# A change to a kernel

A Trainium2 kernel in raw Bass. Each change is traced through the code before it is run; then its result is given, and at the end why.

## The inputs

From the reference program:

~~~python
D_MODEL = 1024
BATCH = 1
SEQ = 256
DEPTH = 2
CHUNK = 64
EPS = 1e-6
NEG_INF = -1e30
HEAD_DIM = 64
N_Q_HEADS = 8
N_KV_HEADS = 2
Q_WIDTH = N_Q_HEADS * HEAD_DIM
KV_WIDTH = N_KV_HEADS * HEAD_DIM
WINDOW = 128
WINDOW_CHUNKS = WINDOW // CHUNK
ROPE_THETA = 500000.0
ROT_DIM = HEAD_DIM // 4
LRU_WIDTH = D_MODEL // 2
LRU_BLOCKS = 8
LRU_BLOCK = LRU_WIDTH // LRU_BLOCKS
CONV_WIDTH = 4
LRU_C = 8.0
IN_SPLITS = (Q_WIDTH, Q_WIDTH + KV_WIDTH, Q_WIDTH + 2 * KV_WIDTH, Q_WIDTH + 2 * KV_WIDTH + LRU_WIDTH)
IN_WIDTH = Q_WIDTH + 2 * KV_WIDTH + 2 * LRU_WIDTH
MIX_WIDTH = Q_WIDTH + LRU_WIDTH
SSM_GROUP = 16
SSM_GROUPS = D_MODEL // SSM_GROUP
SSM_STATE = 64
DT_MIN = 0.001
DT_MAX = 0.1
N_GROUPS = 4
EXPERTS_PER_GROUP = 4
N_EXPERTS = N_GROUPS * EXPERTS_PER_GROUP
TOP_K = 2
D_FF_EXPERT = 512
N_AB = (DEPTH + 1) // 2
N_C = DEPTH // 2
kernel_name = "hybrid_swa_rglru_s5_hmoe_block"
~~~

The reference program's inputs, by name, type and shape:

~~~text
x: float32 [1, 256, 1024]
c: float32 [1, 1024]
positions: int32 [1, 256]
ada_w: float32 [2, 1024, 6144]
ada_b: float32 [2, 6144]
norm_mix_g: float32 [2, 1024]
norm_ffn_g: float32 [2, 1024]
ab_w_in: float32 [1, 1024, 1792]
ab_sinks: float32 [1, 8]
ab_conv_w: float32 [1, 4, 512]
ab_conv_b: float32 [1, 512]
ab_gate_a_w: float32 [1, 8, 64, 64]
ab_gate_a_b: float32 [1, 512]
ab_gate_x_w: float32 [1, 8, 64, 64]
ab_gate_x_b: float32 [1, 512]
ab_lambda: float32 [1, 512]
ab_w_out: float32 [1, 1024, 1024]
s5_a_re: float32 [1, 64, 64]
s5_a_im: float32 [1, 64, 64]
s5_log_dt: float32 [1, 64]
s5_b_re: float32 [1, 64, 64, 16]
s5_b_im: float32 [1, 64, 64, 16]
s5_c_re: float32 [1, 64, 16, 64]
s5_c_im: float32 [1, 64, 16, 64]
s5_d: float32 [1, 64, 16]
s5_glu_w: float32 [1, 1024, 2048]
s5_glu_b: float32 [1, 2048]
moe_wg: float32 [2, 1024, 4]
moe_bg: float32 [2, 4]
moe_we: float32 [2, 1024, 4, 4]
moe_be: float32 [2, 4, 4]
moe_w1: float32 [2, 16, 1024, 512]
moe_w3: float32 [2, 16, 1024, 512]
moe_w2: float32 [2, 16, 512, 1024]
final_g: float32 [1024]
~~~

## The kernel

This version passes the check below. Parts that the changes do not touch are left out, as marked.

~~~python
from contextlib import ExitStack
import concourse.bass as bass
from concourse import mybir
F32 = mybir.dt.float32
I32 = mybir.dt.int32
ALU = mybir.AluOpType
ACT = mybir.ActivationFunctionType
AX = mybir.AxisListType
P = 128
D = 1024
T = 256
NB = T // P
KD = D // P
HALF = 512
CHUNK = 64
HEAD = 64
NQ, NKV = 8, 2
ROT = HEAD // 4
RH = ROT // 2
LRU = 512
LT = LRU // P
CONV = 4
IN_W = NQ * HEAD + 2 * NKV * HEAD + 2 * LRU
NG, EPG = 4, 4
NR = NG + NG * EPG
FF = 512
KF = FF // P
EPS = 1e-6
SCALE = HEAD ** -0.5
ROPE_THETA = 500000.0
STATE, CH = 64, 16
NQT = 32
NJ = T // 2
PI = 3.14159265358979
MAGIC = 12582912.0
TWO_PI = (6.28125, 0.0019340515136718750, 1.2556659817695618e-06)
SLOTS = 6
SLOT = 4096
ASLOTS = 2
ASLOT = 2048
N_WIN, N_WOUT, N_GLU = 4, 2, 4
PER_GROUP = 3 * EPG
N_MOE = NG * PER_GROUP
ADA_BASE = N_WIN + N_WOUT + N_MOE
GLU_BASE = ADA_BASE + 2
MOE_BASE = (N_WIN + N_WOUT, GLU_BASE + N_GLU)
ORDER = [("w1", 0), ("w3", 0), ("w1", 1), ("w3", 1), ("w2", 0), ("w1", 2), ("w3", 2), ("w2", 1),
         ("w1", 3), ("w3", 3), ("w2", 2), ("w2", 3)]
AT = {key: n for n, key in enumerate(ORDER)}
A_UNITS = 12
ADA_SLOT = (4, 5, 3, "a", 4, 5, "a", 4, 5, "a", 4, 5, "a", 0, 1, 2) + (0, 1) * 4
ADA_FIRST = 4
ADA_EARLY = 16
ADA_ALL = 24
SH_M, SC_M, G_M, SH_F, SC_F, G_F = range(6)
PRIMED = dict.fromkeys(('he_ready', 'y_dve', 'heT_ready', 'y_act', 'sil_ready'), 1)
ROWS = {}
# ... lines 58 to 62 left out
N_ROWS = _at
WORK = 14848
class Chain:
    def __init__(self, eng, sem):
        self.eng, self.sem, self.n, self.off = eng, sem, 0, 0
    def link(self, ins):
        ins.then_inc(self.sem, 1)
        self.n += 1
        self.eng.wait_ge(self.sem, self.off + self.n)
    def enter(self, i, per):
        self.off, self.start, self.per = i * per, self.n, per
    def leave(self, turns):
        assert self.n - self.start == self.per, (self.n - self.start, self.per)
        self.n, self.off = self.start + self.per * turns, 0
def build(nc, a, out):
    ctx = ExitStack()
    with ctx:
        def sb(name, shape, dt=F32):
            return ctx.enter_context(nc.sbuf_tensor(name, shape, dt))
        sems = {}
        def S(name):
            if name not in sems:
                sems[name] = ctx.enter_context(nc.semaphore(name))
            return sems[name]
# ... lines 87 to 90 left out
        yg = sb("yg", [P, NG, D])
        grow = sb("grow", [P, D])
        ident = sb("ident", [P, P])
        ones = sb("ones", [P, P])
        before = sb("before", [P, P])
# ... lines 96 to 112 left out
        PS = ctx.enter_context(nc.psum_tensor("PS", [P, 8, HALF], F32))
        bank = [PS[:, i, :] for i in range(8)]
        def w3(off, *dims):
            n = 1
            for d in dims:
                n *= d
            v = work[:, off:off + n]
            if len(dims) == 1:
                return v
            names = " ".join("abcd"[:len(dims)])
            return v.rearrange(f"p ({names}) -> p {names}", **dict(zip("abcd", dims)))
# ... lines 124 to 148 left out
        PT = hT[:, 4:8, :].rearrange("p k t -> p (k t)").rearrange("p (s n) -> p s n", n=HALF)
# ... lines 150 to 157 left out
        heT = w3(o, HALF); o += HALF
        gfrow = w3(o, D); o += D
        Et = w3(o, 2, NQT * 8)
        ca_t = w3(o, 2, HALF)
# ... lines 162 to 164 left out
        MTMP = 0
        hg_lo = hT[:, :, :].rearrange("p k t -> p (k t)").rearrange("p (k n) -> p k n", n=HALF)
        hg_hi = yg[:, 2:4, :].rearrange("p a (k n) -> p (a k) n", n=HALF)
        hg = [hg_lo[:, k, :] if k < 4 else hg_hi[:, k - 4, :] for k in range(KD)]
        pickT = grow[:, :].rearrange("p (e t) -> p e t", t=T)
        acc = [bank[4 + m] for m in range(4)]
        strips = pickW[:, :, :, :].rearrange("p b e n -> p (b e n)")[:, 0:T]
# ... lines 172 to 183 left out
        member = rt[:, 140:172]
        mx2, oh2 = rt[:, 172:180], rt[:, 180:212]
        prio = rt[:, 212:216]
        exp_g, exp_2 = rt[:, 216:224], rt[:, 224:232]
        gsum, e2nd, wt1, wt2 = (rt[:, o_:o_ + NB] for o_ in (232, 234, 236, 238))
        gt = rt[:, 240:248].rearrange("p (b e) -> p b e", b=NB)
        o = T0
        G1 = w3(o, 2, KD, P); o += 2 * KD * P
        G0 = w3(o, 2, KD, P); o += 2 * KD * P
        H1 = w3(o, 2, KD, P); o += 2 * KD * P
        K0 = w3(o, KD, P); o += KD * P
        H0 = w3(o, 2, KD, P)
        E2 = w3(o, 2, NQT, 16)
        E1 = w3(o + 2 * NQT * 16, 2, NQT, 8)
        Ew = w3(o + 3 * NQT * 16, 5, NQT)
        Bl = w3(o, 2, NQT, CH)
        s5i = w3(o + 2 * NQT * CH, 3, P); o += 2 * KD * P
        assert o == WORK
        s5r = yg[:, 2:4, :].rearrange("p a (r n) -> p (a r) n", n=P)
        bt1 = stage.rearrange("p (q c) -> p q c", c=CH)
        bt2 = rtmp.rearrange("p (q c) -> p q c", c=CH)
        Cn = yg[:, 2:4, :].rearrange("p v (k n) -> p v k n", n=P)
        o = 0
        pr = w3(o, 4, HALF); o += 4 * HALF
        gg = w3(o, 2, HALF); o += 2 * HALF
        q_a = w3(o, 4, HALF); o += 4 * HALF
        diagD = w3(o, 2, P); o += 2 * P
        assert o <= T0, o
        qq = [q_a, xhat[:, :, :].rearrange("p b (h n) -> p (b h) n", n=HALF)]
        rot = ring[:, 4:6, :].rearrange("p s (k v n) -> p (s k) v n", v=2, n=HALF)
        rot_d = nc.dram_tensor("rot_tables", [P, KD, 2, HALF], F32).ap()
        actT = yg[:, 2:4, :].rearrange("p a (k t) -> p (a k) t", t=T)
        glub = yg[0:4, 0, 0:HALF]
        arow1 = yg[:, 1, 0:HALF]
        fing = hT[:, 0:4, :].rearrange("p k t -> p (k t)")
        TABLES = ((2, 0, 0, 6), (2, 0, 1, 7), (2, 1, 0, 4), (2, 1, 1, 5),
                  (1, 0, 0, 0), (1, 1, 0, 1), (0, 0, 0, 2), (0, 1, 0, 0),
                  (1, 0, 1, 4), (1, 1, 1, 5), (0, 0, 1, 7), (0, 1, 1, 4))
        K0_BANK = (3, 6)
        GLU_PAIRS = ((0, 0), (0, 1), (1, 0), (1, 1))
        GLU_BANK = ((6, 0), (1, 2), (3, 7), (4, 5))
        BATCHES = ((0, ADA_FIRST), (ADA_FIRST, ADA_EARLY), (ADA_EARLY, ADA_ALL))
        arows = (arow0, arow0, arow1)
        def halves(tab):
            return [tab[u * 64:u * 64 + 64].rearrange("p k (q g c) -> p (k q) g c", g=2, c=CH)[:, :, u, :]
                    for u in range(2)]
        def col(name, k):
            at, n = ROWS[name]
            return cols[:, at + k:at + k + 1]
        def unit_dst(n):
            return ring[:, n % SLOTS, :]
        def ada_unit(u):
            if ADA_SLOT[u] == "a":
                return aslot
            return u3(ADA_SLOT[u])
        ada_turn = lambda u: 16 * (ADA_SLOT[:u].count(ADA_SLOT[u]) + 1)
        def loaded(eng, n, i=None):
            v = 16 * (n // SLOTS + 1)
            if n >= MOE_BASE[1] and (n - ADA_BASE) % SLOTS < 2:
                v -= 16
            eng.wait_ge(S(f"loaded{n % SLOTS}"), v if i is None else v + i * (16 * PER_GROUP // SLOTS))
        def u3(n, c=HALF):
            return ring[:, n % SLOTS, :].rearrange("p (k c) -> p k c", c=c)
        ada_v = a["ada_w"].rearrange("l (k p) n -> l p k n", p=P)
        w1_v = a["moe_w1"].rearrange("l e (k p) f -> l p e k f", p=P)
        w3_v = a["moe_w3"].rearrange("l e (k p) f -> l p e k f", p=P)
        w2_v = a["moe_w2"].rearrange("l e (k p) n -> l p e k n", p=P)
        moe_v = {"w1": w1_v, "w3": w3_v, "w2": w2_v}
        MAXG = NG - 1
        def moe_src(L, w, e):
            return moe_v[w][L, :, e, :, :]
        block = ctx.enter_context(nc.Block())
        @block.sync
        def _(sp_):
            reader = {0: ("q_ps", 2), 1: ("xr_ps", 1), 2: ("gate_ps", 1), 3: ("gate_ps", 2), 4: ("m_ps", 3),
                      5: ("m_ps", 4)}
            reader.update({ADA_BASE + j: ("ada_used", ADA_ALL - 1 + j) for j in range(2)})
            reader.update({GLU_BASE + j: ("glu_ps", 4 * (j // 2) + 3 + j % 2) for j in range(N_GLU)})
            signal = {"w1": "a_ps", "w3": "b_ps", "w2": "y_ps"}
            def free_slot(n):
                m = n - SLOTS
                if m < 0:
                    return
                if m in reader:
                    sp_.wait_ge(S(reader[m][0]), reader[m][1])
                else:
                    L = int(m >= MOE_BASE[1])
                    w, e = ORDER[(m - MOE_BASE[L]) % PER_GROUP]
                    sp_.wait_ge(S(signal[w]), 16 * L + EPG * ((m - MOE_BASE[L]) // PER_GROUP) + e + 1)
            def send(n, src, c, width):
                free_slot(n)
                sp_.dma_start(u3(n, c)[:, :, 0:width], src).then_inc(S(f"loaded{n % SLOTS}"), 16)
            def send_expert(L, j, group):
                w, e = ORDER[j]
                sp_.dma_start(u3(MOE_BASE[L] + j, D if w == "w2" else FF), moe_src(L, w, group * EPG + e)).then_inc(
                    S(f"loaded{(MOE_BASE[L] + j) % SLOTS}"), 16)
            def send_ada(u):
                earlier = [m for m in range(u) if ADA_SLOT[m] == ADA_SLOT[u]]
                if earlier:
                    sp_.wait_ge(S("ada_used"), earlier[-1] + 1)
                c0 = u % A_UNITS * HALF
                sp_.dma_start(ada_unit(u), ada_v[u // A_UNITS, :, :, c0:c0 + HALF]).then_inc(
                    S(f"ada_slot_{ADA_SLOT[u]}"), 16)
# ... lines 287 to 356 left out
        def _(pool):
# ... lines 358 to 432 left out
            for tab, c0 in ((G1, 3), (G0, 5)):
                for w, (s1, s2, op) in enumerate(((0, 1, ALU.subtract), (1, 0, ALU.add))):
                    g.tensor_tensor(bt1[:, :, :], Bl[:, s1, :, :], cb(c0), ALU.mult)
                    ch.link(g.tensor_tensor(bt2[:, :, :], Bl[:, s2, :, :], cb(c0 + 1), ALU.mult))
                    for u, dst in enumerate(halves(tab[:, w])):
                        pr_ = slice(u * 64, u * 64 + 64)
                        ch.link(g.tensor_tensor(dst, bt1[pr_, :, :], bt2[pr_, :, :], op))
            pool.sem_inc(S("b_tables"), 1)
            over_row(0)
# ... lines 442 to 494 left out
        def _(act):
            s = nc.scalar
            for name in ('heT_ready', 'y_act', 'sil_ready'):
                act.sem_inc(S(name), PRIMED[name])
            ch = Chain(act, S("act_order"))
            act.dma_start(crow, a["c"][0].rearrange("(k p) -> k p", p=P)).then_inc(S("c_in"), 16)
            act.dma_start(x[:, :, :], a["x"][0].rearrange("(b p) n -> p b n", p=P)).then_inc(S("x_in"), 16)
            names = {"mix0": a["norm_mix_g"][0:1], "ffn0": a["norm_ffn_g"][0:1],
                     "mix1": a["norm_mix_g"][1:2], "ffn1": a["norm_ffn_g"][1:2],
                     "conv_b": a["ab_conv_b"], "ga_b": a["ab_gate_a_b"], "gx_b": a["ab_gate_x_b"],
                     "lam": a["ab_lambda"]}
            for name, (at, n) in ROWS.items():
                dst = rows[at:at + n, :]
                if name == "s5d":
                    src = a["s5_d"][0].rearrange("(k g) c -> k (g c)", k=KD)
                elif name == "conv_w":
                    src = a["ab_conv_w"][0].rearrange("j (k p) -> (j k) p", p=P)
                else:
                    src = names[name][0].rearrange("(k p) -> k p", p=P)
                act.dma_start(dst, src).then_inc(S("rows_in"), 16)
            for L in range(2):
                act.dma_start(brow[:, L, :], a["ada_b"][L].rearrange("(r p) -> r p", p=P)).then_inc(S("rows_in"), 16)
            act.wait_ge(S("c_ps"), 1)
            ch.link(s.activation(condc[:, :], bank[2][:, 0:KD], ACT.Silu))
            act.wait_ge(S("pool_order"), 1)
            s.activation(condz[:, :, 32], condc[:, :], ACT.Copy).then_inc(S("cond_ready"), 1)
            def norm(n):
                if n == 0:
                    act.wait_ge(S("x_in"), 16)
                else:
                    act.wait_ge(S("x_new"), n)
                s.activation(xhat[:, 0, :], x[:, 0, :], ACT.Square, accum_out=stat[:, 0:1]).then_inc(S("ss_act"), 1)
                act.wait_ge(S("var_ready"), n + 1)
                s.activation(stat[:, 4:6], stat[:, 2:4], ACT.Sqrt).then_inc(S("std_ready"), 1)
            def modulate(n):
                L, sec = n // 2, (SH_M if n % 2 == 0 else SH_F)
                act.wait_ge(S("modA_ready"), n + 1)
                for k in (0, 1, 4, 5):
                    act.wait_ge(S("xT_ps"), 4 * n + k // 2 + 1)
                    s.activation(hT[:, k, :], bank[k // 2][:, (k % 2) * T:(k % 2 + 1) * T], ACT.Identity, scale=modA[:, n, k:k + 1],
                                 bias=mod[:, L, sec, k:k + 1]).then_inc(S("hT_act"), 1)
            def gate_row(n):
                act.wait_ge(S("grow_ps"), n + 1)
                at, row = (4, grow) if n % 2 == 0 else (2, gfrow)
                s.activation(row[:, 0:HALF], bank[at], ACT.Copy)
                s.activation(row[:, HALF:], bank[at + 1], ACT.Copy).then_inc(S("grow_ready"), 1)
            norm(0)
            act.wait_ge(S("c_ps"), 2)
            ch.link(s.activation(cols[:, :], bank[4][:, 0:N_ROWS], ACT.Copy))
            s.activation(adab[:, :, :], bank[5][:, 0:12 * KD].rearrange("p (l n) -> p l n", l=2), ACT.Copy).then_inc(
                S("cols_ready"), 1)
            def rows_out(i):
                act.wait_ge(S("ada_used"), BATCHES[i][1])
                s.activation(arows[i], bank[7], ACT.Copy).then_inc(S("ada_rows"), 1)
            rows_out(0)
            R = s5r
            act.wait_ge(S("s5_in"), 16 * 3)
            s.activation(R[0:NQT, 2, 0:2], s5i[0:NQT, 2, 0:2], ACT.Exp).then_inc(S("s5_act"), 1)
            modulate(0)
            act.wait_ge(S("rope_arg"), 1)
            ch.link(s.activation(sp[:, 1, :], sp[:, 0, :], ACT.Exp))
            ch.link(s.activation(sp[:, 1, :], sp[:, 1, :], ACT.Ln, bias=1.0))
            s.activation(sp[:, 1, :], sp[:, 1, :], ACT.Copy).then_inc(S("sp_ln"), 1)
            act.wait_ge(S("rope_arg"), 2)
            s.activation(rope[:, 4:6, :], rope[:, 2:4, :], ACT.Sin).then_inc(S("rope_ready"), 1)
            act.wait_ge(S("s5_th"), 1)
            s.activation(R[0:NQT, 8:10, :], R[0:NQT, 10:12, :], ACT.Sin)
            s.activation(R[0:NQT, 7, :], R[0:NQT, 5, :], ACT.Exp).then_inc(S("s5_act"), 1)
            for b in range(NB):
                act.wait_ge(S("q_ps"), b + 1)
                s.activation(qkv[:, b, 0:HALF], bank[4 + b], ACT.Copy).then_inc(S("q_evac"), 1)
            act.wait_ge(S("xr_ps"), 1)
            s.activation(xr[:, 0:2, :], bank[0].rearrange("p (j t) -> p j t", j=2), ACT.Copy)
            act.wait_ge(S("xr_ps"), 2)
            s.activation(xr[:, 2:4, :], bank[1].rearrange("p (j t) -> p j t", j=2), ACT.Copy).then_inc(S("xr_ready"), 1)
            act.wait_ge(S("gate_ps"), 2)
            s.activation(gate[:, :, :], PS[:, 2:4, :].rearrange("p b (j t) -> p (b j) t", j=2),
                         ACT.Gelu_apprx_tanh).then_inc(S("gate_ready"), 1)
            act.wait_ge(S("q_ps"), 3)
            s.activation(qT[:, :, :], PS[:, 4:6, :].rearrange("p b (j t) -> p (b j) t", j=2), ACT.Copy).then_inc(
                S("qT_ready"), 1)
            for b in range(NB):
                act.wait_ge(S("s_less_m"), b + 1)
                if b == 0:
# ... lines 579 to 619 left out
            def table_evac(lo, hi):
                for n_ in range(lo, hi):
                    act.wait_ge(S("tab_ps"), n_ + 1)
                    src, w, hf, at = TABLES[n_]
                    blk = bank[at]
                    if n_ < 4:
                        act.wait_ge(S("h1_zero"), 1)
                        for u in range(2):
                            pr_ = slice(u * 64, u * 64 + 64)
                            dst = H1[pr_, w, hf * 4:hf * 4 + 4, :].rearrange("p k (q g c) -> p (k q) g c", g=2, c=CH)[:, :, u, :]
                            src = blk[pr_, :].rearrange("p (k g c) -> p k g c", g=2, c=CH)[:, :, u, :]
                            last = s.activation(dst, src, ACT.Copy, scale=-1.0 if w else 1.0)
                    else:
                        last = s.activation((G0, G1)[src][:, w, hf * 4:hf * 4 + 4, :], blk.rearrange("p (k n) -> p k n", n=P),
# ... lines 634 to 649 left out
                def hg_evac(k):
                    return s.activation(hg[k], bank[0], ACT.Identity, scale=modA[:, n, k:k + 1],
                                        bias=mod[:, L, SH_F, k:k + 1])
# ... lines 653 to 655 left out
                    def silu(e):
                        act.wait_ge(S("a_ps"), e0 + e + 1)
                        s.activation(he[:, e % 2, :], bank[0], ACT.Silu).then_inc(S("sil_ready"), 1)
                    def he_t(e):
                        act.wait_ge(S("heT_ps"), e0 + e + 1)
                        s.activation(heT[:, :], bank[2], ACT.Copy).then_inc(S("heT_ready"), 1)
                    def y_out(e):
                        act.wait_ge(S("y_ps"), e0 + e + 1)
                        s.activation(yg[:, e % 2, 0:HALF], bank[2], ACT.Copy).then_inc(S("y_act"), 1)
# ... lines 665 to 685 left out
                    for k in range(0, KD, 2):
                        act.wait_ge(pe_did, k + 1)
                        hg_evac(k).then_inc(did, 1)
                    act.wait_ge(pe_did, KD + 1)
                    s.activation(pt(0), bank[2], ACT.Copy).then_inc(did, 1)
                    for e in range(EPG):
                        act.wait_ge(S(f"over_used{L}"), SLOTS + 3 * e + 1)
                        s.activation(he[:, 0, :], bank[0], ACT.Silu).then_inc(did, 1)
                        act.wait_ge(pe_did, KD + 1 + e + 1)
                        s.activation(heT[:, :], bank[2], ACT.Copy).then_inc(did, 1)
                        act.wait_ge(S(f"over_used{L}"), SLOTS + 3 * e + 3)
                        s.activation(yg[:, 0, 0:HALF], bank[2], ACT.Copy).then_inc(did, 1)
            ffn(0)
            def k0_evac(half):
                act.wait_ge(S("k0_ps"), half + 1)
                for q4 in range(4):
                    pp = slice(32 * q4, 32 * q4 + 32)
                    last = s.activation(K0[pp, 4 * half:4 * half + 4, 32 * q4:32 * q4 + 32],
                                        bank[K0_BANK[half]][pp, 0:4 * 32].rearrange("p (k c) -> p k c", c=32), ACT.Copy)
                last.then_inc(S("k0_evac"), 1)
            s.activation(warm, ones[:, 0:1], ACT.Sqrt)
            k0_evac(0)
            table_evac(4, 7)
            norm(2)
            table_evac(7, 10)
            modulate(2)
            table_evac(10, 12)
            k0_evac(1)
            s.dma_start(glub, a["s5_glu_b"][0].rearrange("(r n) -> r n", r=4)).then_inc(S("glub_in"), 16)
            def diagonal(k):
                if k >= 2:
                    act.wait_ge(S("y5_ps"), k - 1)
                s.activation(diagD[:, k % 2, :], ident[:, :], ACT.Copy, scale=col("s5d", k)).then_inc(
                    S("diag_ready"), 1)
            act.wait_ge(S("h0_ready"), 1)
            diagonal(0)
            diagonal(1)
            for k in range(KD):
                act.wait_ge(S("y5_ps"), k + 1)
                s.activation(actT[:, k, :].rearrange("p (j l) -> p l j", l=2),
                             bank[4 + k % 2][:, 0:T].rearrange("p (l j) -> p l j", l=2),
                             ACT.Gelu_apprx_tanh).then_inc(S("act_ready"), 1)
                if k + 2 < KD:
                    diagonal(k + 2)
                if k == KD - 2:
                    rows_out(2)
            for m, (h, b) in enumerate(GLU_PAIRS):
                act.wait_ge(S("glu_ps"), 2 * m + 2)
                s.activation(q_a[:, m, :], bank[GLU_BANK[m][1]], ACT.Sigmoid).then_inc(S("glu_sig"), 1)
                if m == 0:
                    gate_row(2)
            ffn(1)
            s.activation(warm, ones[:, 0:1], ACT.Sqrt)
            act.wait_ge(S("x_new"), 4)
            act.dma_start(fing, a["final_g"].rearrange("(o n) -> o n", o=1).to_broadcast([P, D])).then_inc(S("fg_in"), 16)
            norm(4)
        @block.vector
        def _(dve):
            v = nc.vector
            for name in ('he_ready', 'y_dve'):
                dve.sem_inc(S(name), PRIMED[name])
            ch = Chain(dve, S("dve_order"))
            link = ch.link
            def reduce_angle(src, turns, lo, hi):
                link(v.tensor_scalar(turns, src, 1.0 / (2 * PI), MAGIC, ALU.mult, ALU.add))
                link(v.tensor_scalar(turns, turns, -MAGIC, None, ALU.add))
                link(v.scalar_tensor_tensor(hi, turns, -TWO_PI[0], src, ALU.mult, ALU.add))
                link(v.scalar_tensor_tensor(hi, turns, -TWO_PI[1], hi, ALU.mult, ALU.add))
                link(v.scalar_tensor_tensor(hi, turns, -TWO_PI[2], hi, ALU.mult, ALU.add))
                link(v.tensor_scalar(hi, hi, 3.1415925, -3.1415925, ALU.min, ALU.max))
                link(v.scalar_tensor_tensor(lo, hi, -1.0, hi, ALU.mult, ALU.max))
            dve.wait_ge(S("ident_ready"), 1)
            link(v.tensor_tensor(sel, ident[:, 0:32], ident[:, 32:64], ALU.add))
            link(v.tensor_tensor(sel, sel, ident[:, 64:96], ALU.add))
            link(v.tensor_tensor(sel, sel, ident[:, 96:P], ALU.add))
            def norm(n):
                if n == 0:
                    dve.wait_ge(S("x_in"), 16)
                link(v.tensor_tensor_reduce(out=xhat[:, 1, :], in0=x[:, 1, :], in1=x[:, 1, :], scale=1.0, scalar=0.0,
                                            op0=ALU.mult, op1=ALU.add, accum_out=stat[:, 1:2]))
                dve.wait_ge(S("ss_act"), n + 1)
                v.tensor_scalar(stat[:, 2:4], stat[:, 0:2], 1.0 / D, EPS, ALU.mult, ALU.add).then_inc(S("var_ready"), 1)
                dve.wait_ge(S("std_ready"), n + 1)
                link(v.reciprocal(stat[:, 6:8], stat[:, 4:6]))
                for b in range(NB):
                    last = v.tensor_scalar(xhat[:, b, :], x[:, b, :], stat[:, 6 + b:7 + b], None, ALU.mult)
                    if n < 4:
                        last.then_inc(S("xhat_ready"), 1)
                    else:
                        link(last)
            norm(0)
            dve.wait_ge(S("cols_ready"), 1)
            def mod_evac(i):
                lo, hi = BATCHES[i]
                dve.wait_ge(S("ada_cols_ps"), i + 1)
                src = bank[6 if i == 0 else 7][:, 0:4 * (hi - lo)]
                units = lambda ap: ap.rearrange("p (u c) -> p u c", c=4)
                v.tensor_tensor(units(mod[:, :, :, :].rearrange("p l s k -> p (l s k)")[:, 4 * lo:4 * hi]),
                                src.rearrange("p (c u) -> p u c", c=4),
                                units(adab[:, :, :].rearrange("p l n -> p (l n)")[:, 4 * lo:4 * hi]),
                                ALU.add).then_inc(S("mod_cols"), 1)
                dve.wait_ge(S("mod_cols"), i + 1)
            def mod_scale(n):
                L, sec = n // 2, (SC_M if n % 2 == 0 else SC_F)
                at = ROWS[("mix0", "ffn0", "mix1", "ffn1")[n]][0]
                v.scalar_tensor_tensor(modA[:, n, :], mod[:, L, sec, :], 1.0, cols[:, at:at + KD],
                                       ALU.add, ALU.mult).then_inc(S("modA_ready"), 1)
                dve.wait_ge(S("modA_ready"), n + 1)
            def modulate(n):
                L, sec = n // 2, (SH_M if n % 2 == 0 else SH_F)
                for k in (2, 3, 6, 7):
                    dve.wait_ge(S("xT_ps"), 4 * n + k // 2 + 1)
                    v.tensor_scalar(hT[:, k, :], bank[k // 2][:, (k % 2) * T:(k % 2 + 1) * T], modA[:, n, k:k + 1],
                                    mod[:, L, sec, k:k + 1], ALU.mult, ALU.add).then_inc(S("hT_dve"), 1)
            mod_evac(0)
            mod_scale(0)
            modulate(0)
            at, n = ROWS["lam"]
            lam = cols[:, at:at + n]
            link(v.scalar_tensor_tensor(sp[:, 2, :], lam, -1.0, lam, ALU.mult, ALU.max))
            v.tensor_scalar(sp[:, 0, :], sp[:, 2, :], -1.0, None, ALU.mult).then_inc(S("rope_arg"), 1)
# ... lines 807 to 816 left out
            R = s5r
# ... lines 818 to 827 left out
            dve.wait_ge(S("s5_th"), 1)
            row = lambda r: R[q, r, :]
            tt = lambda d, s1, s2, op: v.tensor_tensor(row(d), s1, s2, op)
            tt(14, a_re, a_re, ALU.mult)
            link(tt(15, a_im, a_im, ALU.mult))
            link(tt(14, row(14), row(15), ALU.add))
            link(v.reciprocal(row(14), row(14)))
            dve.wait_ge(S("sp_ln"), 1)
            link(v.tensor_tensor(sp[:, 1, :], sp[:, 1, :], sp[:, 3, :], ALU.add))
            v.tensor_scalar(sp[:, 2, :], sp[:, 1, :], 8.0, None, ALU.mult)
            v.tensor_scalar(sp[:, 3, :], sp[:, 1, :], -8.0, None, ALU.mult).then_inc(S("sp_ready"), 1)
            dve.wait_ge(S("s5_act"), 2)
            tt(4, row(7), row(7), ALU.mult)
            tt(13, row(7), row(9), ALU.mult)
            link(tt(12, row(7), row(8), ALU.mult))
            link(v.tensor_scalar(row(3), row(12), -1.0, None, ALU.add))
            tt(15, row(3), a_re, ALU.mult)
            tt(2, row(13), a_im, ALU.mult)
            tt(0, row(13), a_re, ALU.mult)
            link(tt(1, row(3), a_im, ALU.mult))
            tt(15, row(15), row(2), ALU.add)
            link(tt(0, row(0), row(1), ALU.subtract))
            tt(10, row(15), row(14), ALU.mult)
            link(tt(11, row(0), row(14), ALU.mult))
            tt(15, row(12), row(10), ALU.mult)
            tt(2, row(13), row(11), ALU.mult)
            tt(0, row(12), row(11), ALU.mult)
            link(tt(1, row(13), row(10), ALU.mult))
            tt(5, row(15), row(2), ALU.subtract)
            tt(6, row(0), row(1), ALU.add).then_inc(S("s5_rows"), 1)
            dve.wait_ge(S("kv_ps"), 1)
            link(v.tensor_copy(qkv[:, :, HALF:768], bank[6].rearrange("p (b n) -> p b n", b=NB)))
# ... lines 860 to 951 left out
            def residual(n, waits, psum):
                dve.wait_ge(S("grow_ready"), n + 1)
                tmp = xhat[:, 0, :].rearrange("p (h n) -> p h n", h=2)
                for b in range(NB):
                    for h in range(2):
                        dve.wait_ge(S(waits), (2 * b + h + 1) + 4 * (n // 2))
                        gr = grow[:, h * HALF:(h + 1) * HALF]
                        link(v.tensor_tensor(tmp[:, h, :], psum(b, h), gr, ALU.mult))
                        last = v.tensor_tensor(x[:, b, h * HALF:(h + 1) * HALF], x[:, b, h * HALF:(h + 1) * HALF],
                                               tmp[:, h, :], ALU.add)
                return last
            residual(0, "m_ps", lambda b, h: bank[2 * b + h]).then_inc(S("x_new"), 1)
            dve.wait_ge(S("x_new"), 1)
            def ffn(L):
# ... lines 966 to 1022 left out
                def slots(k9):
                    link(v.tensor_scalar(slotv[:, 64:P], slot_no[:, 64:P], k9[:, 8:9], None, ALU.add))
                def picks(k9):
                    for b in range(NB):
                        for e in range(EPG):
                            last = v.tensor_scalar(pick[:, b, e, :], slotv, k9[:, b * EPG + e:b * EPG + e + 1], None,
                                                   ALU.is_equal)
                    last.then_inc(S("pick_ready"), 1)
                def weighted(k9, sem="weight_ready"):
                    for b in range(NB):
                        for e in range(EPG):
                            last = v.tensor_scalar(pickW[:, b, e, :], slotv, k9[:, b * EPG + e:b * EPG + e + 1],
                                                   gt[:, b, e:e + 1], ALU.is_equal, ALU.mult)
                    last.then_inc(S(sem), 1)
# ... lines 1037 to 1039 left out
                def hg_evac(k):
                    return v.tensor_scalar(hg[k], bank[1], modA[:, n, k:k + 1], mod[:, L, SH_F, k:k + 1], ALU.mult, ALU.add)
# ... lines 1042 to 1045 left out
                    def gated(e):
                        dve.wait_ge(S("sil_ready"), 1 + e0 + e + 1)
                        dve.wait_ge(S("b_ps"), e0 + e + 1)
                        v.tensor_tensor(he[:, e % 2, :], he[:, e % 2, :], bank[1], ALU.mult).then_inc(S("he_ready"), 1)
                    def y_out(e):
                        dve.wait_ge(S("y_ps"), e0 + e + 1)
                        v.tensor_copy(yg[:, e % 2, HALF:], bank[3]).then_inc(S("y_dve"), 1)
# ... lines 1053 to 1090 left out
                for b in range(NB):
                    for h in range(2):
                        link(v.tensor_tensor(tmp[:, h, :], acc[2 * b + h], gfrow[:, h * HALF:(h + 1) * HALF], ALU.mult))
                        last = v.tensor_tensor(x[:, b, h * HALF:(h + 1) * HALF], x[:, b, h * HALF:(h + 1) * HALF],
                                               tmp[:, h, :], ALU.add)
# ... lines 1096 to 1131 left out
            for m, (h, b) in enumerate(GLU_PAIRS):
                dve.wait_ge(S("glu_sig"), m + 1)
                link(v.tensor_tensor(q_a[:, m, :], q_a[:, m, :], bank[GLU_BANK[m][0]], ALU.mult))
                dve.wait_ge(S("grow_ready"), 3)
                link(v.tensor_tensor(q_a[:, m, :], q_a[:, m, :], grow[:, h * HALF:(h + 1) * HALF], ALU.mult))
                last = v.tensor_tensor(x[:, b, h * HALF:(h + 1) * HALF], x[:, b, h * HALF:(h + 1) * HALF], q_a[:, m, :],
                                       ALU.add)
# ... lines 1139 to 1146 left out
        def _(pe):
            mm = nc.tensor.matmul
            PE_ONLY = bass.OrderedEngineSet([pe.engine])
            def tr(dst, src, n=P):
                return nc.tensor.transpose(dst, src, ident[0:n, 0:n])
            def bcol(ap, n=P):
                return ap.to_broadcast([ap.shape[0], n])
# ... lines 1154 to 1157 left out
            pe.wait_ge(S("pool_order"), 4)
            pe.wait_ge(S("cond_ready"), 1)
            pe.wait_ge(S("dve_order"), 3)
            def ada(lo, hi):
                for u in range(lo, hi):
                    pe.wait_ge(S(f"ada_slot_{ADA_SLOT[u]}"), ada_turn(u))
                    if u == ADA_FIRST:
                        pe.wait_ge(S("ada_rows"), 1)
                    if u == ADA_EARLY:
                        pe.wait_ge(S("tab_evac"), 11)
                    r = u % ADA_EARLY
                    first, final = [u == b[0] for b in BATCHES], [u == b[1] - 1 for b in BATCHES]
                    for k in range(KD):
                        j = k % 4
                        last = mm(bank[7][32 * j:32 * j + 32, :], condz[:, k, 32 - r:64 - r], ada_unit(u)[:, k, :],
                                  start=any(first) and k < 4, stop=any(final) and k >= 4)
                    last.then_inc(S("ada_used"), 1)
            def ada_cols(i):
                pe.wait_ge(S("ada_rows"), i + 1)
                lo, hi = BATCHES[i]
                n, r = hi - lo, lo % ADA_EARLY
                for c4 in range(4):
                    last = mm(bank[6 if i == 0 else 7][:, c4 * n:(c4 + 1) * n], arows[i][:, c4 * P:(c4 + 1) * P],
                              sel[:, r:r + n], start=True, stop=True)
                last.then_inc(S("ada_cols_ps"), 1)
            def turn_x(n):
                for b in range(NB):
                    pe.wait_ge(S("xhat_ready"), 2 * n + b + 1)
                    for c in range(4):
                        for kk in range(2):
                            last = tr(bank[c][:, kk * T + b * P:kk * T + (b + 1) * P],
                                      xhat[:, b, (2 * c + kk) * P:(2 * c + kk + 1) * P])
                        if b == NB - 1:
                            last.then_inc(S("xT_ps"), 1)
            def hT_ready(n):
                pe.wait_ge(S("hT_act"), 4 * n + 4)
                pe.wait_ge(S("hT_dve"), 4 * n + 4)
            def gate_row(n):
                L, sec = n // 2, (G_M if n % 2 == 0 else G_F)
                pe.wait_ge(S("mod_cols"), (2, 2, 3, 3)[n])
                at = 4 if n % 2 == 0 else 2
                for k in range(KD):
                    last = mm(bank[at + k // 4][:, (k % 4) * P:(k % 4 + 1) * P], bcol(mod[:, L, sec, k:k + 1]),
                              ident[:, :], start=True, stop=True)
                last.then_inc(S("grow_ps"), 1)
            ada(0, 2)
            turn_x(0)
            ada(2, ADA_FIRST)
            pe.wait_ge(S("rows_in"), 16 * (len(ROWS) + 2))
            tr(bank[4][:, 0:N_ROWS], rows, N_ROWS)
            tr(bank[5][:, 0:6 * KD], brow[:, 0, :], 6 * KD)
            tr(bank[5][:, 6 * KD:12 * KD], brow[:, 1, :], 6 * KD).then_inc(S("c_ps"), 1)
            ada_cols(0)
            hT_ready(0)
            loaded(pe, 0)
            for b in range(NB):
                for k in range(KD):
                    last = mm(bank[4 + b], hT[:, k, b * P:(b + 1) * P], u3(0)[:, k, :], start=k == 0, stop=k == KD - 1)
                last.then_inc(S("q_ps"), 1)
            loaded(pe, 1)
            for b in range(NB):
                for k in range(KD):
                    last = mm(bank[6][:, b * 256:(b + 1) * 256], hT[:, k, b * P:(b + 1) * P], u3(1)[:, k, 0:256],
                              start=k == 0, stop=k == KD - 1)
            last.then_inc(S("kv_ps"), 1)
            ada(4, 6)
            def feature_tile(dst, w):
                for k in range(KD):
                    last = mm(dst, w[:, k, :], hT[:, k, :], start=k == 0, stop=k == KD - 1)
                return last
            for j in range(LT):
                at = 768 + j * P
                if j == 2:
                    loaded(pe, 2)
                w = u3(at // HALF)[:, :, at % HALF:at % HALF + P]
                last = feature_tile(bank[j // 2][:, (j % 2) * T:(j % 2 + 1) * T], w)
                if j % 2:
                    last.then_inc(S("xr_ps"), 1)
                    ada(6 + j // 2, 7 + j // 2)
            for j in range(LT):
                at = 1280 + j * P
                if j == 2:
                    loaded(pe, 3)
                w = u3(at // HALF)[:, :, at % HALF:at % HALF + P]
                last = feature_tile(bank[2 + j // 2][:, (j % 2) * T:(j % 2 + 1) * T], w)
                if j % 2:
# ... lines 1244 to 1267 left out
            for b in range(NB):
                n_k = P * (b + 1)
                for i in range(4):
                    for r in range(2):
                        h = 2 * i + r
                        if b == 0:
                            dst = PS[:, r, i * P:(i + 1) * P]
                        else:
                            dst = PS[:, (4, 2)[r] + i // 2, (i % 2) * T:(i % 2 + 1) * T]
                        pp = slice(64 * r, 64 * r + 64)
                        last = mm(dst, qT[pp, i, b * P:(b + 1) * P], kT[pp, h // 4, 0:n_k], start=True, stop=True)
                last.then_inc(S("s_ps"), 1)
            ada(10, 12)
# ... lines 1281 to 1283 left out
            def turn_p(f):
                b, part = pieces[f]
                pe.wait_ge(S("p_ready"), b + 1)
                pe.wait_ge(S("s_less_m"), b + 1)
                if f >= 2:
                    pe.wait_ge(S("pT_ready"), f - 1)
                pp = P0 if b == 0 else P1
                for m, (hh, kb) in enumerate(part):
                    last = tr(bank[6 if f % 2 == 0 else 0][:, m * P:(m + 1) * P], pp[:, hh, kb * P:(kb + 1) * P])
                last.then_inc(S("pT_ps"), 1)
            def weigh(f):
                b, part = pieces[f]
                pe.wait_ge(S("pT_ready"), f + 1)
                for m, (hh, kb) in enumerate(part):
                    r, i = hh // 4, hh % 4
                    h = 2 * i + r
                    at = (NQ + NKV) * HEAD + (h // 4) * HEAD
                    last = mm(bank[(1, 4)[b]][64 * r:64 * r + 64, i * P:(i + 1) * P], qkv[:, kb, at:at + HEAD],
                              PT[:, f % 2, m * P:(m + 1) * P], start=kb == 0, stop=kb == b)
                last.then_inc(S("pv_done"), 1)
# ... lines 1304 to 1330 left out
            def turn_tables(lo, hi):
                for n_ in range(lo, hi):
                    src, w, hf, at = TABLES[n_]
                    if n_ == 0:
                        pe.wait_ge(S("cn_in"), 64)
# ... lines 1336 to 1341 left out
                    for kk in range(4):
                        last = tr(bank[at][:, kk * P:(kk + 1) * P], (G0, G1, Cn)[src][:, w, hf * 4 + kk, :])
                    last.then_inc(S("tab_ps"), 1)
            turn_tables(0, 4)
            pe.wait_ge(S("x_new"), 1)
            def product_up(dst, e, w, narrow, block_in=None):
                for k in range(KD):
                    if block_in is not None:
                        block_in(k)
                    if narrow:
                        for u in range(2):
                            last = mm(dst[64 * u:64 * u + 64, 0:256], hg[k][:, e * P:e * P + 64],
                                      w[:, k, 256 * u:256 * u + 256], start=k == 0, stop=k == KD - 1)
                    else:
                        last = mm(dst, hg[k][:, e * P:(e + 1) * P], w[:, k, :], start=k == 0, stop=k == KD - 1)
                return last
            def turn_he(src, narrow):
                for c4 in range(2 if narrow else 4):
                    last = tr(bank[2][:, c4 * P:(c4 + 1) * P], src[:, c4 * P:(c4 + 1) * P])
                return last
            def product_down(w, narrow):
                steps = [(h, c4) for h in range(2) for c4 in range(KF)]
                if narrow:
                    steps = [(h, c4) for c4 in range(KF) for h in range(2)]
                for h, c4 in steps:
                    at = (c4 % 2) * P + (c4 // 2) * 64 if narrow else c4 * P
                    dst = bank[2 + h][64 * h:64 * h + 64, :] if narrow else bank[2 + h]
                    last = mm(dst, heT[:, at:at + (64 if narrow else P)], w[:, c4, h * HALF:(h + 1) * HALF],
                              start=c4 == 0, stop=c4 == KF - 1)
                return last
            def gather_block(k, narrow):
                n_s = 64 if narrow else P
                for b in range(NB):
                    last = mm(bank[k % 2].rearrange("p (e n) -> p e n", n=P)[:, :, 0:n_s], xhat[:, b, k * P:(k + 1) * P],
                              pick[:, b, :, 0:n_s], start=b == 0, stop=b == NB - 1)
                return last
            def turn_weights():
                for e in range(EPG):
                    for b in range(NB):
                        last = tr(bank[2 + e // 2][:, (e % 2) * T + b * P:(e % 2) * T + (b + 1) * P], pickW[:, b, e, :])
                return last
            def scatter(e, at, narrow):
                for b in range(NB):
                    for h in range(2):
                        pp = slice(64 * h, 64 * h + 64) if narrow else slice(0, P)
                        last = mm(acc[2 * b + h], pickT[pp, e, b * P:(b + 1) * P], yg[pp, at, h * HALF:(h + 1) * HALF],
                                  start=False, stop=False)
                return last
            def ffn(L):
# ... lines 1391 to 1396 left out
                for k in range(KD):
                    pe.wait_ge(S(("hT_act", "hT_dve")[k // 2 % 2]), 4 * n + k // 4 * 2 + k % 2 + 1)
                    j = k % 4
                    at = (L * KD + k) * NR
                    last = mm(bank[6][32 * j:32 * j + 32, 0:T], wr_f[:, at:at + 32], hT[:, k, :], start=k < 4, stop=k >= 4)
                last.then_inc(S("strip_ps"), 1)
                gate_row(n)
# ... lines 1404 to 1408 left out
                def open_acc(m):
                    mm(acc[m], bcol(before[0:1, 0:1]), condz[0:1, :, :].rearrange("p k n -> p (k n)"), start=True, stop=False)
# ... lines 1411 to 1425 left out
                    def gather(narrow):
                        pe.wait_ge(S("pick_ready"), 5 * L + i + 1)
                        pe.wait_ge(S("sil_ready"), 1 + e0)
                        pe.wait_ge(S("he_ready"), 1 + e0)
                        for k in range(KD):
                            if k >= 2:
                                pe.wait_ge(S(("hg_act", "hg_dve")[k % 2]), 4 * gi + k // 2)
                            gather_block(k, narrow).then_inc(S("gathered"), 1)
                    def weights():
                        pe.wait_ge(S("weight_ready"), gi + 1)
                        pe.wait_ge(S("grow_ready"), 2 * L + 2)
                        pe.wait_ge(S("y_act"), 1 + e0)
                        pe.wait_ge(S("y_dve"), 1 + e0)
                        turn_weights().then_inc(S("pt_ps"), 1)
                    def up(e, narrow):
                        def hg_in(k):
                            if k == 0:
                                pe.wait_ge(S("hg_act"), 4 * gi + 4)
                            if k % 2:
                                pe.wait_ge(S("hg_dve"), 4 * gi + k // 2 + 1)
                        for w, sem, last_reader, bk in (("w1", "a_ps", "sil_ready", 0), ("w3", "b_ps", "he_ready", 1)):
                            j = AT[(w, e)]
                            loaded(pe, n0 + j, i)
                            if e >= 1:
                                pe.wait_ge(S(last_reader), 1 + e0 + e)
                            product_up(bank[bk], e, u3(n0 + j), narrow, hg_in if e == 0 and bk == 0 else None).then_inc(S(sem), 1)
                    def spread(e, narrow):
                        pe.wait_ge(S("y_act"), 1 + e0 + e + 1)
                        pe.wait_ge(S("y_dve"), 1 + e0 + e + 1)
                        scatter(e, e % 2, narrow)
# ... lines 1456 to 1470 left out
                    def group(narrow):
                        gather(narrow)
                        up(0, narrow)
                        weights()
                        up(1, narrow)
                        down(0, narrow)
                        up(2, narrow)
                        down(1, narrow)
                        up(3, narrow)
                        down(2, narrow)
                        down(3, narrow)
                        spread(3, narrow)
# ... lines 1483 to 1524 left out
                def aside():
                    with nc.body(f"wide{L}", parent=head, valid_engines=PE_ONLY):
                        group(False)
                        nc.br(f"group_end{L}", engines=PE_ONLY)
                    with nc.body(f"over{L}", parent=exit_, valid_engines=PE_ONLY):
                        overflow()
                        nc.br(f"no_over{L}", engines=PE_ONLY)
                return aside
            aside0 = ffn(0)
            def k0_half(half):
                for k in range(4 * half, 4 * half + 4):
                    for w in range(2):
                        for q4 in range(4):
                            cc = slice(32 * q4, 32 * q4 + 32)
                            last = mm(bank[K0_BANK[half]][cc, (k % 4) * 32:(k % 4 + 1) * 32], G1[:, w, k, cc], H1[:, w, k, cc],
                                      start=w == 0, stop=w == 1)
                last.then_inc(S("k0_ps"), 1)
            pe.wait_ge(S("b_tables"), 1)
            k0_half(0)
            turn_tables(4, 8)
            pe.wait_ge(S("x_new"), 2)
            k0_half(1)
            turn_tables(8, 11)
            pe.wait_ge(S("tab_evac"), 8)
            pe.wait_ge(S("k0_evac"), 1)
            turn_x(2)
            turn_tables(11, 12)
            hT_ready(2)
            def states(k):
                if k:
                    pe.wait_ge(S("s_used"), k)
                if k == 4:
                    pe.wait_ge(S("tab_evac"), 12)
                for w in range(2):
                    for l, tab in enumerate((G0, G1)):
                        for q4 in range(4):
                            pp = slice(32 * q4, 32 * q4 + 32)
                            last = mm(bank[q4][:, w * NJ:(w + 1) * NJ], tab[pp, w, k, :], hT[pp, k, l::2],
                                      start=l == 0, stop=l == 1)
                last.then_inc(S("s5_ps"), 1)
            def outputs(k):
                m = k % 2
                dst = bank[4 + m]
                pe.wait_ge(S("diag_ready"), k + 1)
                if k >= 2:
                    pe.wait_ge(S("act_ready"), k - 1)
                else:
                    pe.wait_ge(S("tab_evac"), 12)
                    pe.wait_ge(S("k0_evac"), 2)
                mm(dst[:, 0:T], diagD[:, m, :], hT[:, k, :].rearrange("p (j l) -> p l j", l=2), start=True, stop=False)
                mm(dst[:, 0:NJ], K0[:, k, :], hT[:, k, 0::2], start=False, stop=False)
                pe.wait_ge(S("q_ready"), k + 1)
                for w in range(4):
                    for l, tab in ((1, H1), (0, H0)):
                        n = NJ - 1 + l
                        for q4 in range(4):
                            cc = slice(32 * q4, 32 * q4 + 32)
                            last = mm(dst[cc, NJ:T] if l else dst[cc, 1:NJ], tab[:, w // 2, k, cc],
                                      qq[m][:, w, q4 * NJ:q4 * NJ + n], start=False, stop=w == 3 and l == 0)
                last.then_inc(S("y5_ps"), 1)
            def glu_bias(m, part):
                r = GLU_PAIRS[m][0] + 2 * part
                mm(bank[GLU_BANK[m][part]], bcol(ident[0:4, r:r + 1]), glub, start=True, stop=False)
            def glu_blocks(m, part, lo, hi):
                h, b = GLU_PAIRS[m]
                n = GLU_BASE + 2 * h + part
                loaded(pe, n)
                for k in range(lo, hi):
                    last = mm(bank[GLU_BANK[m][part]], actT[:, k, b * P:(b + 1) * P], u3(n)[:, k, :], start=False,
                              stop=k == KD - 1)
                if hi == KD:
                    last.then_inc(S("glu_ps"), 1)
            pe.wait_ge(S("h0_ready"), 1)
            states(0)
            for k in range(KD):
                if k + 1 < KD:
                    states(k + 1)
                ada(ADA_EARLY + k, ADA_EARLY + k + 1)
                if k == 2:
                    pe.wait_ge(S("glub_in"), 16)
                    glu_bias(0, 0)
                if k >= 2:
                    pe.wait_ge(S("act_ready"), k)
                    glu_blocks(0, 0, 0 if k == 2 else k - 1, k)
                if k == KD - 1:
                    pe.wait_ge(S("s_used"), KD)
                    glu_bias(0, 1)
                    glu_blocks(0, 1, 0, 3)
                outputs(k)
            glu_blocks(0, 1, 3, KD - 1)
            ada_cols(2)
            pe.wait_ge(S("act_ready"), KD)
            glu_blocks(0, 0, KD - 1, KD)
            glu_blocks(0, 1, KD - 1, KD)
            gate_row(2)
            for m in range(1, 4):
                if m == 3:
                    pe.wait_ge(S("grow_ready"), 3)
                for part in range(2):
                    glu_bias(m, part)
                    glu_blocks(m, part, 0, KD)
            pe.wait_ge(S("x_new"), 3)
            aside1 = ffn(1)
            done = nc.cur_bb
            nc.br("pe_end", engines=PE_ONLY)
            aside0()
            aside1()
            nc.switch_bb("pe_end", parent=done)
_OUT = (1, T, D)
def kernel(**inputs):
    import numpy as np
    import concourse.bacc as bacc
    from concourse.bass_utils import run_bass_kernel_spmd
    nc = bacc.Bacc("TRN2", target_bir_lowering=False, num_devices=1)
    arrays, a = {}, {}
    for name, value in inputs.items():
        value = np.ascontiguousarray(value)
        arrays[f"in_{name}"] = value
        a[name] = nc.dram_tensor(f"in_{name}", value.shape, mybir.dt.from_np(value.dtype), kind="ExternalInput").ap()
    out = nc.dram_tensor("out", _OUT, F32, kind="ExternalOutput").ap()
    build(nc, a, out)
    r = run_bass_kernel_spmd(nc, [arrays], core_ids=[0])
    return r.results[0]["out"]
~~~

## The check

Each version is built for the chip and then run in the instruction-level simulator with its race detector on. The run must end, and the outputs must be finite and agree with the reference within bounds. A version can fail by a data race, a semaphore race, a deadlock, NaN or inf, wrong values, a read of memory that it has not written, or a refusal by the build. The simulator fills memory that was never written with NaN and refuses most reads of bytes that still belong to an earlier tile.

## Change 1, to the kernel above

~~~diff
--- before.py
+++ after.py
@@ -221,7 +221,7 @@
                   (1, 0, 1, 4), (1, 1, 1, 5), (0, 0, 1, 7), (0, 1, 1, 4))
         K0_BANK = (3, 6)
         GLU_PAIRS = ((0, 0), (0, 1), (1, 0), (1, 1))
-        GLU_BANK = ((6, 0), (1, 2), (3, 7), (4, 5))
+        GLU_BANK = ((6, 5), (0, 1), (7, 4), (2, 3))
         BATCHES = ((0, ADA_FIRST), (ADA_FIRST, ADA_EARLY), (ADA_EARLY, ADA_ALL))
         arows = (arow0, arow0, arow1)
         def halves(tab):
@@ -535,7 +535,7 @@
                                  bias=mod[:, L, sec, k:k + 1]).then_inc(S("hT_act"), 1)
             def gate_row(n):
                 act.wait_ge(S("grow_ps"), n + 1)
-                at, row = (4, grow) if n % 2 == 0 else (2, gfrow)
+                at, row = 4 if n == 0 else 2, grow if n % 2 == 0 else gfrow
                 s.activation(row[:, 0:HALF], bank[at], ACT.Copy)
                 s.activation(row[:, HALF:], bank[at + 1], ACT.Copy).then_inc(S("grow_ready"), 1)
             norm(0)
@@ -723,7 +723,7 @@
             for k in range(KD):
                 act.wait_ge(S("y5_ps"), k + 1)
                 s.activation(actT[:, k, :].rearrange("p (j l) -> p l j", l=2),
-                             bank[4 + k % 2][:, 0:T].rearrange("p (l j) -> p l j", l=2),
+                             bank[4][:, 0:T].rearrange("p (l j) -> p l j", l=2),
                              ACT.Gelu_apprx_tanh).then_inc(S("act_ready"), 1)
                 if k + 2 < KD:
                     diagonal(k + 2)
@@ -1195,7 +1195,7 @@
             def gate_row(n):
                 L, sec = n // 2, (G_M if n % 2 == 0 else G_F)
                 pe.wait_ge(S("mod_cols"), (2, 2, 3, 3)[n])
-                at = 4 if n % 2 == 0 else 2
+                at = 4 if n == 0 else 2
                 for k in range(KD):
                     last = mm(bank[at + k // 4][:, (k % 4) * P:(k % 4 + 1) * P], bcol(mod[:, L, sec, k:k + 1]),
                               ident[:, :], start=True, stop=True)
@@ -1564,10 +1564,10 @@
                 last.then_inc(S("s5_ps"), 1)
             def outputs(k):
                 m = k % 2
-                dst = bank[4 + m]
+                dst = bank[4]
                 pe.wait_ge(S("diag_ready"), k + 1)
-                if k >= 2:
-                    pe.wait_ge(S("act_ready"), k - 1)
+                if k:
+                    pe.wait_ge(S("act_ready"), k)
                 else:
                     pe.wait_ge(S("tab_evac"), 12)
                     pe.wait_ge(S("k0_evac"), 2)
@@ -1603,24 +1603,27 @@
                 if k == 2:
                     pe.wait_ge(S("glub_in"), 16)
                     glu_bias(0, 0)
+                    glu_bias(0, 1)
                 if k >= 2:
                     pe.wait_ge(S("act_ready"), k)
-                    glu_blocks(0, 0, 0 if k == 2 else k - 1, k)
+                    for part in range(2):
+                        glu_blocks(0, part, 0 if k == 2 else k - 1, k)
                 if k == KD - 1:
                     pe.wait_ge(S("s_used"), KD)
-                    glu_bias(0, 1)
-                    glu_blocks(0, 1, 0, 3)
+                    glu_bias(1, 0)
+                    glu_blocks(1, 0, 0, 3)
                 outputs(k)
-            glu_blocks(0, 1, 3, KD - 1)
+            glu_blocks(1, 0, 3, KD - 1)
             ada_cols(2)
             pe.wait_ge(S("act_ready"), KD)
-            glu_blocks(0, 0, KD - 1, KD)
-            glu_blocks(0, 1, KD - 1, KD)
+            for part in range(2):
+                glu_blocks(0, part, KD - 1, KD)
+            glu_blocks(1, 0, KD - 1, KD)
             gate_row(2)
             for m in range(1, 4):
                 if m == 3:
                     pe.wait_ge(S("grow_ready"), 3)
-                for part in range(2):
+                for part in range(1 if m == 1 else 0, 2):
                     glu_bias(m, part)
                     glu_blocks(m, part, 0, KD)
             pe.wait_ge(S("x_new"), 3)
~~~

### Trace

**Step 1. Hunks in order.**
- `GLU_BANK` becomes `((6, 5), (0, 1), (7, 4), (2, 3))`, the banks of the four GLU pairs.
- ACT `gate_row`: `at` is 4 only for n = 0; n = 2 reads banks 2 and 3. The row choice is unchanged.
- ACT gelu loop: reads `bank[4][:, 0:T]` for every k instead of alternating banks 4 and 5.
- PE `gate_row`: the same bank choice.
- PE `outputs`: `dst = bank[4]`, and the wait is `act_ready >= k` for k >= 1.
- PE k loop: `glu_bias(0, 1)` and the blocks of pair 0 part 1 begin at k = 2. At k = 7 pair 1 part 0 (bank 0) begins.
- PE tail: pair 0's two parts finish, then pair 1 part 0, then `gate_row(2)`. The m = 1 loop runs part 1 only.

**Step 2. Is one output bank reused safely?** `outputs(0)` waits `tab_evac` 12 and `k0_evac` 2. TABLES puts bank 4 at entries 2, 8 and 11, so all are evacuated by then. `outputs(1)` now waits `act_ready` 1, which ACT's gelu 0 increments after reading bank 4. `outputs(4)` waits 4, met by gelu 3; `outputs(7)` waits 7, met by gelu 6. The wait stands before the diagonal matmul, whose `start=True` clears the whole bank. ACT's gelu k waits `y5_ps` k + 1, incremented by the last matmul of `outputs(k)`, and the Trainium skill's TensorE page says matmuls complete in program order. Writer and reader alternate.

**Step 3. Can that tighter alternation deadlock?** `outputs(k)` needs `diag_ready` k + 1. ACT issues `diagonal(k)` in its trip k - 2, after gelu k - 2, so for k = 1 it is before the loop and for k = 7 it is in trip 5. `diagonal(k)` itself waits `y5_ps >= k - 1`, already met. ACT trip 6 sets `act_ready` 7 and only then calls `rows_out(2)`, which waits `ada_used` 24. PE reaches `ada(23, 24)` in its k = 7 trip before waiting `act_ready` 7. After `rows_out(2)` ACT waits `y5_ps` 8, from `outputs(7)`, which needs only `act_ready` 7. No cycle among the printed lines. The DVE lines giving `q_ready` and `s_used` are left out; the PE still issues `states(k + 1)` before `outputs(k)`.

**Step 4. Is bank 5 free from k = 2 onward?** `glu_bias(0, 1)` opens bank 5 with `start=True`. Its users in TABLES are entries 3 and 9, both covered by `tab_evac` 12 in `outputs(0)`, which precedes k = 2 on the queue. The old odd outputs are gone, and ACT's gelu no longer reads bank 5. No printed PE line writes bank 5 until the group closes, so no other start clears its bits. Bank 6 was K0_BANK[1], covered by `k0_evac` 2.

**Step 5. Bias operand and weight readiness.** `glub_in` 16 is waited just before `glu_bias(0, 0)`, so part 1's bias also has its row: r = 0 + 2 = 2, inside `ident[0:4, ...]`. `glu_blocks(0, 1, ...)` uses unit n = 56 + 1 = 57, slot 57 % 6 = 3, and waits `loaded3 >= 16 * (9 + 1)` = 160. Slot 3 holds units 3, 9, ..., 57: ten loads, 160. The count agrees. This wait moves from k = 7 to k = 2, so the question is whether unit 57 is sent without needing later PE work. `free_slot(57)` looks at unit 51, a layer 0 expert, finished before this. The order of sends in the sync body is left out. Sending 57 behind an ada unit that waits on a later `ada_used` would matter, but no printed line shows that. It stays an unknown.

**Step 6. Do the split ranges cover each k once?** Pair 0, both parts: k = 2 covers 0 and 1, k = 3 covers 2, k = 5 covers 4, k = 7 covers 6; the tail covers 7. Pair 1 part 0: 0 to 2, then 3 to 6, then 7. In the loop `act_ready >= k` covers `actT` up to k - 1; blocks 3 to 6 follow `act_ready` 7, and block 7 follows `act_ready` 8. Pair 1 is (h, b) = (0, 1), so part 0 uses unit 56 with the second token block. Every range closes.

**Step 7. Does `glu_ps` keep its meaning?** Increments come with `hi == KD`: pair 0 part 0 gives 1, pair 0 part 1 gives 2, pair 1 part 0 gives 3, pair 1 part 1 gives 4, then 5 to 8. ACT waits 2m + 2, so its sigmoid of pair 0 at bank 5 follows both parts, and pair 1 follows 4. The sync reader table wants 3 for unit 56, 4 for 57, 7 for 58 and 8 for 59. The last read of 56 is pair 1 part 0, count 3. Slot reuse stays guarded.

**Step 8. Banks 0 to 3 after the states.** `glu_bias(1, 0)` writes bank 0 after `s_used >= KD`, in the k = 7 trip, where no `states` follows. Bank 1 (pair 1 part 1) and banks 2 and 3 (`gate_row(2)`) come later on the same queue, under that same wait. ACT's `gate_row(2)` waits `grow_ps` 3 and reads 2 and 3, matching the PE. PE pair 3 writes 2 and 3 after `grow_ready` 3, which follows ACT's second copy; the Trainium skill's PSUM page gives ScalarE a strict FIFO, and the first copy precedes it. ACT reaches that gate row after pair 0's sigmoid, whose `glu_ps` 2 precedes `gate_row(2)` on the PE. No mutual wait.

**Step 9. Bank 7 for pair 2.** The ada group closes at u = 23; ACT copies bank 7 and raises `ada_rows` 3; `ada_cols(2)` waits that and rewrites bank 7. DVE's `mod_evac(2)` reads it and raises `mod_cols` 3, which PE `gate_row(2)` waits. Pair 2 follows, so bank 7 is free. Bank 4, pair 2 part 1, follows `act_ready` 8, ACT's last gelu read.

**Step 10. Cross-engine bank overlap in the tail.** ACT on bank 5 and DVE on bank 6 (pair 0) meet the PE on banks 0, 2, 3, 1, 7, 4; ACT on 2 and 3 meets the PE on 1, 7, 4. DVE's bank 0 product waits `glu_sig` 2, after both parts of pair 1. No bank is rewritten within the four pairs. `ffn(1)` begins after `x_new` 3; its increment in the GLU tail is left out, but the DVE reads to be drained remain those of pairs 0 to 3.

**Step 11. Weighing.** No printed line fails. The riskiest new access is the PE's reuse of bank 4 at each k, closed by `pe.wait_ge(S("act_ready"), k)`. The remaining doubt is the unseen send position of unit 57, which could only produce a hang. The forecast is a pass.

Verdict before the run: it passes the check (chance of passing: 90 in 100).

### Result

The version passed the check. It also gave the right result on a Trainium2 chip.

## Why change 1 passed

A near version failed with a data race:

~~~text
PsumBankConflict: PSUM bank conflict (core 0): PE WRITE(PS) and the earlier Activation READ(PS) both use PSUM bank 4, partitions 0-31, and nothing orders them: the earlier instruction is Activation instruction #189 and engine PE is only synchronized with Activation instructions through #188.
Prior Instruction I-1193 : ACT Activation wait:S[y5_ps]>=1 out=[dt.float32@yg_set+2048:[[4096, 128], [1, 2], [2, 128]]] in=[dt.float32@PS_set+2048:[[4096, 128], [1, 256]], 0, 1, 0] func=ActivationFunctionType.Gelu_apprx_tanh  update:S[act_ready]++1
[cut]
~~~

From that version to this one:

~~~diff
--- before.py
+++ after.py
@@ -536,5 +536,5 @@
             def gate_row(n):
                 act.wait_ge(S("grow_ps"), n + 1)
-                at, row = (4, grow) if n % 2 == 0 else (2, gfrow)
+                at, row = 4 if n == 0 else 2, grow if n % 2 == 0 else gfrow
                 s.activation(row[:, 0:HALF], bank[at], ACT.Copy)
                 s.activation(row[:, HALF:], bank[at + 1], ACT.Copy).then_inc(S("grow_ready"), 1)
@@ -724,5 +724,5 @@
                 act.wait_ge(S("y5_ps"), k + 1)
                 s.activation(actT[:, k, :].rearrange("p (j l) -> p l j", l=2),
-                             bank[4][:, (k % 2) * T:(k % 2 + 1) * T].rearrange("p (l j) -> p l j", l=2),
+                             bank[4][:, 0:T].rearrange("p (l j) -> p l j", l=2),
                              ACT.Gelu_apprx_tanh).then_inc(S("act_ready"), 1)
                 if k + 2 < KD:
@@ -1565,8 +1565,8 @@
             def outputs(k):
                 m = k % 2
-                dst = bank[4][:, m * T:(m + 1) * T]
+                dst = bank[4]
                 pe.wait_ge(S("diag_ready"), k + 1)
-                if k >= 2:
-                    pe.wait_ge(S("act_ready"), k - 1)
+                if k:
+                    pe.wait_ge(S("act_ready"), k)
                 else:
                     pe.wait_ge(S("tab_evac"), 12)
@@ -1624,5 +1624,5 @@
                 if m == 3:
                     pe.wait_ge(S("grow_ready"), 3)
-                for part in range(2):
+                for part in range(1 if m == 1 else 0, 2):
                     glu_bias(m, part)
                     glu_blocks(m, part, 0, KD)
~~~

`outputs(k)` now writes one bank, so the easiest break is the PE rewriting bank 4 while ACT's gelu of trip k - 1 still reads it. In `outputs` two lines hold it: `if k:` with `pe.wait_ge(S("act_ready"), k)`. They decide at k = 1; from k = 2 the PE's k loop already waits `act_ready` k before `glu_blocks`, ahead of `outputs(k)`. Gelu k - 1 is the increment that brings `act_ready` to k, so the first matmul of `outputs(k)` follows that read.

The near version also used only bank 4, in alternating column halves, but kept `if k >= 2:` and `act_ready` k - 1. There `outputs(1)` took the `else` branch, with no `act_ready` wait. The message's prior instruction I-1193 waits `y5_ps>=1` and reads `PS_set+2048`, which is bank 4 in gelu 0. The PE writer is not named, but the printed lines leave only `outputs(1)`: it is the next PE write to bank 4 after gelu 0 may start, and trip 2 of the PE's k loop waits `act_ready` 2 before `outputs(2)`.

The deciding rule is the Trainium skill's PSUM page: two engines on the same bank and 32-partition quadrant collide even at disjoint columns. The message applies the same rule, so the column split could not help.

In the kernel before the change, `outputs(1)` could go without an `act_ready` wait because `bank[4 + m]` put it in bank 5 while gelu 0 read bank 4. This version was right on a chip; the near version on a chip is not run.

The trace in hindsight. Step 2 decided it: it followed the reuse of bank 4 at several trips, `outputs(1)` among them, and closed it with `act_ready` k, the wait that `outputs(1)` lacks in the near version. Step 5 rested on left-out sync lines for the send position of unit 57; the completed run settles that it does not hang. Step 3 left the lines behind `q_ready` and `s_used` unseen, and step 10 left the `x_new` increment of the GLU tail unseen; the pass reports no hang or race there.

To carry over. When output tiles that alternated between two PSUM banks are folded into one, check that the writer waits for the reader of the immediately preceding tile; putting the tiles in separate columns of the bank does not keep two engines apart.
